# A change to a kernel

A Trainium2 kernel in Tile. Each change is traced through the code before it is run; then its result is given, and at the end why.

## The inputs

From the reference program:

~~~python
D_MODEL = 1024
BATCH = 1
SEQ = 2048
DEPTH = 1
CHUNK = 64
N_MIXERS = 4
N_HEADS = 16
HEAD_DIM = D_MODEL // N_HEADS
SB_BLOCK = 128
GMLP_BLOCK = 128
GMLP_WIDTH = 2 * D_MODEL
GMLP_GROUPS = 8
CONV_WIDTH = 3
BAND_CHUNKS = 8
REL_CLIP = 128
D_FF = -(-8 * D_MODEL // (3 * 256)) * 256
EPS = 1e-6
kernel_name = "hybrid_chunk_causal_trunk"
_drawn_inputs = setup_inputs
def setup_inputs(seed: int = 0) -> dict:
    key = jax.random.key(seed)
    ks = jax.random.split(key, 21)
    na, nb, ncv, nd = (_n_layers_of(m) for m in range(N_MIXERS))
    D = D_MODEL
    nrm = lambda k, shape: jax.random.normal(k, shape, jnp.float32)
    return {
        "x": nrm(ks[0], (BATCH, SEQ, D)),
        "c": nrm(ks[1], (BATCH, D)),
        "ada_w": _dense(ks[2], (DEPTH, D, 6 * D), D, 0.5),
        "ada_b": 0.02 * nrm(ks[3], (DEPTH, 6 * D)),
        "norm_g": 1.0 + 0.1 * nrm(ks[4], (DEPTH, 4, D)),
        "ffn_w_in": _dense(ks[5], (DEPTH, D, 2 * D_FF), D),
        "ffn_w_out": _dense(ks[6], (DEPTH, D_FF, D), D_FF),
        "sb_w_qkv": _dense(ks[7], (na, D, 3 * D), D),
        "sb_w_o": _dense(ks[8], (na, D, D), D),
        "sg_w_in": _dense(ks[9], (nb, D, 2 * GMLP_WIDTH), D),
        "sg_ln_g": 1.0 + 0.1 * nrm(ks[10], (nb, GMLP_WIDTH)),
        "sg_w_s": _dense(ks[11], (nb, GMLP_GROUPS, GMLP_BLOCK, GMLP_BLOCK), GMLP_BLOCK),
        "sg_bias": 1.0 + 0.1 * nrm(ks[12], (nb, GMLP_GROUPS, GMLP_BLOCK)),
        "sg_w_out": _dense(ks[13], (nb, GMLP_WIDTH, D), GMLP_WIDTH),
        "sc_w_in": _dense(ks[14], (ncv, D, 3 * D), D),
        "sc_conv_w": _dense(ks[15], (ncv, CONV_WIDTH, D), CONV_WIDTH),
        "sc_w_out": _dense(ks[16], (ncv, D, D), D),
        "cb_w_qkv": _dense(ks[17], (nd, D, 3 * D), D),
        "cb_rel_bias": 0.5 * nrm(ks[18], (nd, N_HEADS, 2 * REL_CLIP + 1)),
        "cb_w_o": _dense(ks[19], (nd, D, D), D),
    }
def setup_inputs(seed=0):
    import zlib
    import numpy as np
    out = dict(_drawn_inputs(seed))
    spreads = {}
    factors = {}
    for name, (base, spread) in spreads.items():
        noise = np.random.default_rng([zlib.crc32(name.encode()), seed]).standard_normal(out[name].shape)
        drawn = base * np.exp(spread * noise) if base else spread * noise
        out[name] = __import__('jax').numpy.asarray(drawn.astype(out[name].dtype))
    for name, factor in factors.items():
        out[name] = (out[name] * factor).astype(out[name].dtype)
    return out
~~~

## The kernel

This version passes the check below. Parts that the changes do not touch are left out, as marked.

~~~python
from contextlib import ExitStack
from itertools import count
import concourse.bass as bass
import concourse.tile as tile
from concourse import mybir
from concourse.masks import make_identity
from concourse._compat import with_exitstack
F32 = mybir.dt.float32
F32R = mybir.dt.float32r
AF = mybir.ActivationFunctionType
ALU = mybir.AluOpType
PSUM = bass.MemoryType.PSUM
DRAM = bass.MemoryType.DRAM
P = 128
D = 1024
S = 2048
KC = D // P
NH = 16
HD = 64
NPAIR = NH // 2
BT = 512
NB = S // BT
FF = 2816
FC = FF // P
EPS = 1e-6
QK_SCALE = HD ** -0.5
PARKED = (1, 0)
STEPS = [(p, b) for p in range(NPAIR) for b in range(NB)]
STEPS.insert(1, STEPS.pop(STEPS.index(PARKED)))
EARLY = STEPS[:2]
VGAP = 2
BY_COLUMNS = 1
def value_halves(p, b):
    if p == NPAIR - 1 or (p, b) == PARKED:
        return []
    if p == 0 or (p, b) == (2, PARKED[1]):
        return [0, 1]
    return [p % 2 ^ 1]
def value_group(p):
    return (p + 1) // 2
def slices_of(p, b):
    return 2 * KC + KC * len(value_halves(p, b)) + VGAP
SLICES = [0, 0] + [slices_of(p, b) for p, b in STEPS[2:]]
# ... lines 44 to 46 left out
def needs():
    weight = 0.0
    for p in range(NPAIR):
        for b in range(NB):
            at = STEPS.index((p, b)) if (p, b) != PARKED else STEPS.index((p, 1)) - 1
            yield weight, sum(SLICES[: at + 1]) + 1 + MARGIN
            weight += 8 * (b + DIAG_WEIGHT)
def pace_points():
    hull = [(0.0, AHEAD)]
    for point in list(needs())[2:]:
        while len(hull) > 1:
# ... lines 58 to 60 left out
            hull.pop()
        hull.append(point)
    return hull
PACE = pace_points()
def pace(weight):
    for (w0, n0), (w1, n1) in zip(PACE, PACE[1:]):
        if weight <= w1:
            break
# ... lines 69 to 75 stand in the diff
    [("av", 9), ("score", 0), ("proj", 0), ("turn", 6), ("turn", 5),
     ("sig", 0), ("stick", 0), ("high", 6), ("low", 6)],
    [("av", 9), ("score", 0), ("proj", 0), ("high", 6), ("low", 6), ("sig", 0), ("stick", 0)],
]
LATE_FROM, LATE_STEP = 120, 2
SPLIT_FROM, SPLIT_STEP = 160, 4
WO_STEP = 3
OUT_BEFORE = 28
H2_STEP = 3
BY_FEATURES = (1, 3)
X_AT = {
    (2, 1, 4): [("square", 2, 0)],
    (2, 1, 5): [("square", 2, 1)],
    (2, 1, 6): [("square", 2, 2)],
    (2, 1, 7): [("square", 2, 3), ("scale", 2, 0), ("scale", 2, 1)],
    (2, 0, 0): [("scale", 2, 2), ("load", 3)],
# ... lines 92 to 99 left out
}
NORM_AT = {
    None: [], 1: [],
    2: [(0, 6), (2, 2), (3, 2), (3, 4), (3, 6)],
# ... lines 104 to 113 stand in the diff
        for tag, gap in PLACES:
            if gap:
                pool = ctx.enter_context(tc.tile_pool(name=f"gap_{tag}", bufs=1))
                self.of[f"gap_{tag}"] = pool
                tc.nc.vector.memset(pool.tile([P, gap // 4], F32, name=f"gap_{tag}"), 0.0)
            self.of[tag] = ctx.enter_context(tc.tile_pool(name=f"at_{tag}", bufs=1))
        self.rest = ctx.enter_context(tc.tile_pool(name="rest", bufs=1))
    def tile(self, shape, dtype, name, tag, bufs):
        return self.of.get(tag, self.rest).tile(shape, dtype, name=name, tag=tag, bufs=bufs)
@with_exitstack
def hybrid_trunk_kernel(
# ... lines 125 to 137 left out
    wv: bass.AP,
# ... lines 139 to 142 left out
):
    nc = tc.nc
    const = ctx.enter_context(tc.tile_pool(name="const", bufs=1))
    dram = ctx.enter_context(tc.tile_pool(name="dram", bufs=1, space=DRAM))
# ... lines 147 to 163 left out
    gate_rows = dram.tile([2, P, D], F32, name="gate_rows")
    q_park = dram.tile([P, 2, BT], F32, name="q_park")
    k_park = dram.tile([P, 2, BT], F32, name="k_park")
    v_s = {
        (p, b): dram.tile([P, 4, 2, 2, HD], F32, name=f"v_s{p}_{b}")
        for p in range(NPAIR) for b in range(NB) if (p, b) != EARLY[0]
    }
    h_s = [dram.tile([P, KC, 2, BT], F32, name=f"h_s{b}") for b in range(NB)]
    o_s = [dram.tile([2, NPAIR, P, BT], F32, name=f"o_s{b}") for b in range(NB)]
    wo_s = [dram.tile([P, KC, 2, BT], F32, name=f"wo_s{half}") for half in range(2)]
    x1_s = dram.tile([S, D], F32, name="x1_s")
    h2_s = [dram.tile([P, KC, BT], F32, name=f"h2_s{b}") for b in range(NB)]
    h2_t = [dram.tile([P, 4, KC // 2, BT], F32, name=f"h2_t{s}") for s in range(NB // 2)]
    act_s = {
        (product, s): dram.tile([P, 4, FC // 2, P], F32, name=f"act_s{product}_{s}")
        for product in range(1, 8) for s in range(NB // 2)
# ... lines 180 to 182 left out
        nc.scalar.activation(junk, src, AF.Square, accum_out=ssq)
# ... lines 184 to 189 left out
        nc.tensor.matmul(acc, lhs[0], rhs[0], start=first, stop=False, **kw)
        nc.tensor.matmul(acc, lhs[0], rhs[1], start=False, stop=False, **kw)
        nc.tensor.matmul(acc, lhs[1], rhs[0], start=False, stop=last, **kw)
    att = Places(ctx, tc)
    zps = ctx.enter_context(tc.tile_pool(name="zps", bufs=3, space=PSUM))
# ... lines 195 to 201 left out
    weights, keys, values, queries = {}, {}, {}, {}
# ... lines 203 to 209 left out
        hl = att.tile([P, 2, KC, P], F32R, name=f"w{p}_{t}", tag="wkq", bufs=BUFS["wkq"])
# ... lines 211 to 213 left out
    def load_value_weights(g, half, tag="wraw"):
# ... lines 215 to 218 left out
        hl = att.tile([P, 2, KC // 2, 2 * P], F32R, name=f"wv{g}_{half}", tag="wv", bufs=BUFS["wv"])
# ... lines 220 to 224 left out
        hl = value_weights(g, half)
# ... lines 226 to 253 left out
    def ada_done(seg, ps, which, ks=slice(0, KC)):
# ... lines 255 to 265 left out
    def late_modulation(segs, tag, n, ahead, waits, pool, ptag, acc_tag="tmp", rows_tag="wraw", settle=3, pace=1, inside=None):
        chunks = [(seg, half, k0) for seg in segs for half in range(2) for k0 in range(0, KC, n)]
        loaded = []
        def load():
            if len(loaded) < len(chunks):
                loaded.append(ada_load(*chunks[len(loaded)], n, tag, BUFS[tag]))
        for _ in range(ahead):
            load()
        for at, (seg, half, k0) in enumerate(chunks):
            if ahead == 0 or at == 0:
                if ahead == 0:
                    load()
                for _ in range(waits):
                    yield
            if k0 == 0:
                acc = att.tile([P, BT], F32, name=f"aacc{seg}_{half}", tag=acc_tag, bufs=BUFS[acc_tag])
            for i in range(n):
                ada_add(acc, loaded[at], k0, i, k0 + i == 0)
                for _ in range(pace):
                    yield
            if ahead:
                load()
            if k0 + n < KC:
                continue
# ... lines 290 to 293 left out
            for _ in range(settle):
                yield
            while inside and slice_at[0] not in inside:
                yield
            ps = pool.tile([P, BT], F32, name=f"ap{seg}_{half}", tag=ptag)
            if seg in (2, 5):
                nc.tensor.matmul(ps, ones, acc, start=True, stop=True)
                nc.vector.tensor_tensor(rows[:, 0], ps, rows[:, 0], op=ALU.add)
# ... lines 302 to 307 left out
            yield
    x_tiles, x_norm, x_rstd, x_cols, x_row = {}, {}, {}, {}, {}
    x_places = {}
    def x_load(b, *which, tag="v"):
        for i in which or range(4):
            r0 = b * BT + i * P
            if b == 3 and i > 1:
                if i == 2:
                    x_places[b] = att.tile([P, 2, D], F32, name=f"x{b}_{i}", tag="qt", bufs=BUFS["qt"])
                tok = x_places[b][:, i % 2]
            else:
                tok = att.tile([P, D], F32, name=f"x{b}_{i}", tag=tag, bufs=BUFS[tag])
            nc.sync.dma_start(tok, x[r0 : r0 + P])
            x_tiles[b, i] = tok
    def cols_load(b, *which):
        for m in which or range(KC // 2):
            cols = att.tile([P, 2, BT], F32, name=f"xc{b}_{m}", tag="kt", bufs=BUFS["kt"])
            nc.sync.dma_start(cols, xt[b // 2, :, 2 * m : 2 * m + 2])
            x_cols[b, 2 * m], x_cols[b, 2 * m + 1] = cols[:, 0], cols[:, 1]
    def x_square(b, i):
        junk = x_tiles[b, i]
        if b == 0:
            junk = x_norm[b, i] = att.tile([P, D], F32, name=f"xn{b}_{i}", tag="kt", bufs=BUFS["kt"])
        elif b == 2:
            if i == 0:
                x_places["junk"] = att.tile([P, D], F32, name=f"xj{b}", tag="v", bufs=BUFS["v"])
            junk = x_places["junk"]
        x_rstd[b, i] = rms_scale(att, x_tiles[b, i], f"n0_{b}_{i}", junk=junk)
    def x_scale(b, i):
        tok = x_tiles.pop((b, i))
        if b > 0:
            x_norm[b, i] = tok
        nc.vector.tensor_scalar(x_norm[b, i], tok, x_rstd.pop((b, i)), None, op0=ALU.mult)
    def x_spread(b, i):
        nc.vector.tensor_scalar(x_tiles[b, i][:, :P], ones, x_rstd.pop((b, i)), None, op0=ALU.mult)
    def x_share(b):
        pool, tag = (tps, "t") if b < 2 else (accps, "acc")
        pt = pool.tile([P, BT], F32, name=f"xr{b}", tag=tag)
        for i in range(4):
            tok = x_tiles.pop((b, i))
            nc.tensor.transpose(pt[:, i * P : (i + 1) * P], tok[:, :P], ident)
        x_row[b] = pt
        if b > 1:
            x_row[b] = att.tile([P, BT], F32, name=f"xv{b}", tag="tmp", bufs=BUFS["tmp"])
            nc.scalar.copy(x_row[b], pt)
    x_do = {
        "load": lambda b: x_load(b, tag="wraw"), "cols": cols_load, "square": x_square, "scale": x_scale,
# ... lines 355 to 374 left out
    def modulate(hl, b, k):
        gain, add = g_eff[:, 0, k : k + 1], mod[:, 0, k : k + 1]
        if b not in BY_FEATURES:
            u = att.tile([P, BT], F32, name=f"hf{b}_{k}", tag="tmp", bufs=BUFS["tmp"])
            nc.scalar.activation(u, x_turn(b, k), AF.Identity, bias=add, scale=gain)
            nc.vector.tensor_copy(hl[:, 0], u)
            nc.vector.tensor_tensor(hl[:, 1], u, f32(hl[:, 0]), op=ALU.subtract)
            return
        u = x_cols.pop((b, k))
        if k % 2 == 0 or b == 1:
            nc.scalar.activation(hl[:, 0], u, AF.Identity, bias=add)
            nc.vector.scalar_tensor_tensor(
                hl[:, 1], u, add, f32(hl[:, 0]), op0=ALU.add, op1=ALU.subtract
            )
        else:
            nc.scalar.activation(u, u, AF.Identity, bias=add, scale=gain)
# ... lines 391 to 403 stand in the diff
            return
        if k % 2 == 0:
            ht = att.tile([P, 2, 2, BT], F32R, name=f"ht0_{b}_{k // 2}", tag="ht", bufs=BUFS["ht"])
            norm_h.setdefault(b, []).extend([ht[:, 0], ht[:, 1]])
            norm_tile[b] = ht
        for ahead in range(0 if k == 0 else k + 2, min(k + 3, KC)):
            scale_cols(b, ahead)
        modulate(norm_h[b][k], b, k)
        if k % 2 == 1:
            out_of = h_s[b][:, k - 1 : k + 1], f32(norm_tile[b])
            if b == 1 and k < 4:
# ... lines 415 to 421 stand in the diff
        for e in range(2):
            for part in range(2):
                nc.sync.dma_start(
                    f32(kt[part * HD : (part + 1) * HD, e]), k_park[e * HD : (e + 1) * HD, part]
                )
        qt = att.tile([P, 2, 2, BT], F32R, name=f"qt{p}_{b}", tag="qt", bufs=BUFS["qt"])
        for e in range(2):
            for half in range(2):
                nc.sync.dma_start(
                    f32(qt[half * HD : (half + 1) * HD, e]), q_park[e * HD : (e + 1) * HD]
                )
        v = att.tile([P, 4, 2, 2, HD], F32R, name=f"v{p}_{b}", tag="v", bufs=BUFS["v"])
        nc.sync.dma_start(f32(v), v_s[p, b])
        keys[p, b], queries[p, b], values[p, b] = kt, qt, v
    def project(at):
        p, b = STEPS[at]
        begun = at < 2
        parked = (p, b) == PARKED
# ... lines 440 to 446 stand in the diff
                    first_norm(1, 2 + (t == 0))
                return first_acc[p, t]
            acc = accps.tile([P, BT], F32, name=f"pj{p}_{b}_{t}", tag="acc")
            for k in range(KC):
                if t == 1 and p == 0:
                    first_norm(b, NORM_IN_KEYS[b].get(k, KC))
                for what, *which in X_AT.get((at, t, k), []):
                    x_do[what](*which)
# ... lines 455 to 460 stand in the diff
                else:
                    value_product(acc, value_group(p), h, t - 2, k)
                slice_at[0] = k
                yield
            return acc
        halves_of_v = value_halves(p, b)
        def ready_weights(t, k):
            first_v = t > 1 and t - 2 == halves_of_v[0]
            if b == NB - 1 and p + 1 < NPAIR:
# ... lines 470 to 475 left out
                if first_v and k == 1:
                    split_weights(p + 1, 0)
                if t == 3 and k == 4 and p + 2 < NPAIR:
                    load_value_weights(p // 2 + 1, 0)
            if STEPS[at - 1] == (p - 1, NB - 1) and p % 2 == 1 and p + 1 < NPAIR:
# ... lines 481 to 485 left out
                    split_value_weights(value_group(p), 1)
        def split(acc, tag):
            place = "wraw" if parked else "qkn"
            hl = att.tile([P, 2, BT], F32R, name=f"{tag}n{p}_{b}", tag=place, bufs=BUFS[place])
            nc.scalar.copy(hl[:, 0], acc)
            nc.vector.tensor_tensor(hl[:, 1], acc, f32(hl[:, 0]), op=ALU.subtract)
            return hl
        closing = (p, b) == (NPAIR - 1, NB - 1)
# ... lines 494 to 502 stand in the diff
            kt = att.tile([P, 2, BT], F32R, name=f"kt{p}_{b}", tag="kt", bufs=BUFS["kt"])
            for e in range(2):
                for part in range(2):
                    nc.sync.dma_start(
                        f32(kt[part * HD : (part + 1) * HD, e]), f32(n[e * HD : (e + 1) * HD, part])
# ... lines 508 to 515 stand in the diff
                nc.sync.dma_start(*out_of)
        else:
            qt = att.tile([P, 2, 2, BT], F32R, name=f"qt{p}_{b}", tag="qt", bufs=BUFS["qt"])
            for e in range(2):
                for half in range(2):
                    nc.sync.dma_start(
                        f32(qt[half * HD : (half + 1) * HD, e]), f32(n[e * HD : (e + 1) * HD])
# ... lines 523 to 534 stand in the diff
            for pair in range(2):
                nc.sync.dma_start(
                    v_s[2 * value_group(p) + pair, b][:, 2 * half : 2 * half + 2], f32(vn[:, :, pair])
# ... lines 538 to 560 stand in the diff
        for qb in range(NB)
        for e in range(2)
        for sc in range(qb, -1, -1)
    ]
    def projections():
        for at in range(len(STEPS)):
            yield from project(at)
# ... lines 568 to 577 left out
    def score(i, r):
        p, e, qb, sc = units[i]
# ... lines 580 to 589 left out
    def sigmoids(i, r):
        z = scores.pop((i, r))
        p, e, qb, sc = units[i]
# ... lines 593 to 603 left out
    def break_sticks(i, r):
        p, e, qb, sc = units[i]
        left, rest, a, n = sticks.pop((i, r))
        rev = slice(n - 1, None, -1)
        if sc == qb:
            nc.vector.tensor_tensor_scan(
                rest[:, rev], left[:, rev], begin[:, BT - n : BT][:, rev],
                initial=0.0, op0=ALU.mult, op1=ALU.add,
# ... lines 612 to 623 left out
    def turn(i, j):
        p, e, qb, sc = units[i]
# ... lines 626 to 636 left out
        hl = att.tile([P, 2, BT], F32R, name=f"aT{i}_{j}", tag="aT", bufs=BUFS["aT"])
# ... lines 638 to 640 left out
        hl, t0 = halves[i, j]
# ... lines 642 to 647 left out
        hl, t0 = halves.pop((i, j))
        if sc == qb and j == 0:
            accs[p, e, qb] = accps.tile([P, BT], F32, name=f"o{p}_{e}_{qb}", tag="acc")
        acc = accs[p, e, qb]
# ... lines 652 to 658 left out
            o = att.tile([P, BT], F32, name=f"os{p}_{e}_{qb}", tag="tmp", bufs=BUFS["tmp"])
# ... lines 660 to 666 left out
    def row_load(m):
# ... lines 668 to 676 left out
        for seg in range(2):
            src = ada_cols_first[seg] if m == BY_COLUMNS else ada_rows[m - (m > BY_COLUMNS), seg]
# ... lines 679 to 701 left out
    K_HALVES = [slice(0, KC // 2), slice(KC // 2, KC)]
    def weights_load(half, *which):
        ks = K_HALVES[half]
        for of in which:
# ... lines 706 to 713 left out
    def weights_high(half, *which):
        ks = K_HALVES[half]
        for of in which:
# ... lines 717 to 724 left out
                        att.tile([P, KC, P], F32R, name=f"w{p}_{t}_{j}", tag="aT", bufs=BUFS["aT"])
# ... lines 726 to 728 left out
                    hl = att.tile([P, 2, KC, P], F32R, name=f"w{p}_{t}", tag="wkq", bufs=BUFS["wkq"])
                    weights[p, t] = hl[:, 0], hl[:, 1]
            nc.scalar.copy(weights[p, t][0][:, ks], raws[p, t][:, ks])
    def weights_low(half, *which):
        ks = K_HALVES[half]
        for of in which:
# ... lines 735 to 756 left out
        t = att.tile([P, BT], F32, name=f"hf0_{m}", tag="tmp", bufs=BUFS["tmp"])
# ... lines 758 to 762 left out
    def high(m):
        if m % 2 == 0:
            ht = att.tile([P, 2, 2, BT], F32R, name=f"ht0_0_{m // 2}", tag="ht", bufs=BUFS["ht"])
# ... lines 766 to 769 left out
        hl = first_h[m]
# ... lines 771 to 778 left out
        for _ in range(n):
# ... lines 780 to 808 left out
    for half in range(2):
# ... lines 810 to 815 left out
    for half in range(2):
        nc.scalar.activation(c_rows[:, c_halves[half]], c_spread[half], AF.Sigmoid)
    for half in range(2):
# ... lines 819 to 829 left out
    first_acc = {
        of: accps.tile([P, BT], F32, name=f"pj0_0_{n}", tag="acc")
        for n, of in enumerate([(0, 1), (0, 0), ("v", 0)])
# ... lines 833 to 851 left out
    for n, of in enumerate([(1, 1), (1, 0), ("v", 1)]):
        first_acc[of] = zps.tile([P, BT], F32, name=f"pj1_0_{n}", tag="z")
# ... lines 854 to 939 left out
    late = late_modulation((2, 3, 4), "wraw", 2, 0, 3, accps, "acc", inside=range(2, 5))
# ... lines 941 to 943 left out
    def after(slices, fn, *args):
        tasks.append((now + slices, next(serial), fn, args))
# ... lines 946 to 963 left out
    HALVES = [slice(0, BT), slice(BT, D)]
    def mean_square(ssq, tag):
        ms = att.tile([P, 1], F32, name=f"{tag}_ms", tag="rms_ms", bufs=4)
        nc.vector.tensor_scalar(ms, ssq[0], 1.0 / D, EPS, op0=ALU.mult, op1=ALU.add)
        ms2 = att.tile([P, 1], F32, name=f"{tag}_ms2", tag="rms_ms2", bufs=4)
        nc.vector.scalar_tensor_tensor(ms2, ssq[1], 1.0 / D, ms, op0=ALU.mult, op1=ALU.add)
# ... lines 970 to 972 left out
    def sum_squares(src, tag):
        junk = att.tile([P, BT], F32, name=f"{tag}_junk", tag="tmp", bufs=BUFS["tmp"])
        ssq = att.tile([P, 1], F32, name=f"{tag}_ssq", tag="rms_ssq", bufs=10)
        nc.scalar.activation(junk, src, AF.Square, accum_out=ssq)
        return ssq
    x1_tiles, x1_norm, y_ps, y_gated, y_ssq, y_rstd = {}, {}, {}, {}, {}, {}
    def x1_load(b, i):
        r0 = b * BT + i * P
        xt = att.tile([P, D], F32, name=f"xr{b}_{i}", tag="aT", bufs=BUFS["aT"])
        nc.sync.dma_start(xt, x[r0 : r0 + P])
        x1_tiles[b, i] = xt
    def y_square(b, i, half):
        acc = y_ps.pop((b, i, half))
        y_ssq[b, i, half] = sum_squares(acc, f"y{b}_{i}_{half}")
        if (b, half) == (0, 0):
# ... lines 988 to 994 stand in the diff
        y_gated[b, i, half] = t
    y_held = {}
    def y_gate(i):
        t = y_gated[0, i, 0]
        nc.vector.tensor_tensor(t, t, gate[0], op=ALU.mult)
    def y_norm(b, i):
        y_rstd[b, i] = mean_square([y_ssq.pop((b, i, h)) for h in range(2)], f"y{b}_{i}")
    def x1_add(b, i):
        rstd, x1 = y_rstd.pop((b, i)), x1_tiles[b, i]
        for half, sl in enumerate(HALVES):
            nc.vector.scalar_tensor_tensor(
                x1[:, sl], y_gated.pop((b, i, half)), rstd, x1[:, sl], op0=ALU.mult, op1=ALU.add
# ... lines 1007 to 1009 left out
    def x1_square(b, i):
        ssq = [sum_squares(x1_tiles[b, i][:, sl], f"x1{b}_{i}_{h}") for h, sl in enumerate(HALVES)]
        y_rstd[b, i] = mean_square(ssq, f"x1{b}_{i}")
    def x1_scale(b, i):
        rstd, x1 = y_rstd.pop((b, i)), x1_tiles.pop((b, i))
        for half, sl in enumerate(HALVES):
# ... lines 1016 to 1018 left out
    def h2_turn(b, k):
# ... lines 1020 to 1025 left out
        full = att.tile([P, BT], F32, name=f"h2f{b}_{k}", tag="tmp", bufs=BUFS["tmp"])
        nc.scalar.activation(
            full, pt, AF.Identity, bias=shift[:, 1, k : k + 1], scale=g_eff[:, 1, k : k + 1]
        )
        nc.sync.dma_start(h2_s[b][:, k], full)
    o_parts, o_sum, o_split = {}, {}, {}
    def o_load(b, k):
        tag = "qt" if b else "wraw"
# ... lines 1034 to 1051 stand in the diff
        for half, sl in enumerate(HALVES):
            for k in range(KC):
                raw = att.tile([P, BT], F32, name=f"wor{half}_{k}", tag="tmp", bufs=BUFS["tmp"])
                nc.sync.dma_start(raw, wo[k][:, sl])
                yield
                yield
                hl = att.tile([P, 2, BT], F32R, name=f"wos{half}_{k}", tag="qkn", bufs=BUFS["qkn"])
                nc.scalar.copy(hl[:, 0], raw)
                nc.gpsimd.tensor_tensor(hl[:, 1], raw, f32(hl[:, 0]), op=ALU.subtract)
                yield
                nc.sync.dma_start(wo_s[half][:, k], f32(hl))
                yield
    def wo_load(half, k2, tag):
        hl = att.tile([P, 2, 2, BT], F32R, name=f"wo{half}_{k2}", tag=tag, bufs=BUFS[tag])
        nc.sync.dma_start(f32(hl), wo_s[half][:, 2 * k2 : 2 * k2 + 2])
        w_o[half, 2 * k2], w_o[half, 2 * k2 + 1] = hl[:, 0], hl[:, 1]
    def lead_in(first, end):
        for n in range(first, end + 3):
            if n < end:
                o_load(0, n)
            if first <= n - 2 < end:
                o_add(0, n - 2)
            if first <= n - 3 < end:
                o_prep(0, n - 3)
            yield
    def gate_load(which, tiles):
        for half, sl in enumerate(HALVES):
            tiles.append(att.tile([P, BT], F32, name=f"gate{which}_{half}", tag="w", bufs=BUFS["w"]))
            nc.sync.dma_start(tiles[half], gate_rows[which, :, sl])
    def out_projection(b):
        tiles = [(i, half) for i in range(4) for half in range(2)]
        if b in (0, NB - 1):
            tiles.sort(key=lambda t: t[1])
        for at, (i, half) in enumerate(tiles):
            y_ps[b, i, half] = bank("x", at % (4 if b else 2), f"y{b}_{i}_{half}")
            for k in range(KC):
                ts = slice(i * P, (i + 1) * P)
                mm3(
                    y_ps[b, i, half], (o_split[b, k][:, 0, ts], o_split[b, k][:, 1, ts]),
# ... lines 1091 to 1094 left out
                yield
            after(1, y_square, b, i, half)
            if half == 0:
                continue
# ... lines 1099 to 1101 left out
            held = LAST_HELD if (b, i) == (NB - 1, 3) else 0
# ... lines 1103 to 1107 left out
    def beside_out(b, n):
        first, step = (32, 3) if b == 0 else (0, 4)
        if b + 1 < NB and n >= first and (n - first) % step == 0 and (n - first) // step < KC + 3:
            at = (n - first) // step
            if at < KC:
                o_load(b + 1, at)
            if 2 <= at < KC + 2:
                o_add(b + 1, at - 2)
            if 3 <= at:
                o_prep(b + 1, at - 3)
# ... lines 1118 to 1121 left out
        if 0 < b < NB - 1 and n % 16 == 8:
            x1_load(*divmod(4 * b + n // 16 + 1, 4))
        if b == NB - 2 and n >= 38 and (n - 38) % 4 == 0 and (n - 38) // 4 < H4:
            kt = (n - 38) // 4
            sums_load(0, kt)
            for at in range(4):
                after(10 + 2 * at, sums_make, 0, kt, at)
            after(20, sums_store, 0, kt)
        if b == NB - 1:
# ... lines 1131 to 1142 left out
            for product, add, split in ((1, 0, 33), (5, 34, 36), (6, 37, 41), (3, 40, 45), (7, 43, 0)):
                if n == add > 0:
# ... lines 1145 to 1154 left out
    ahead_of_wo = lead_in(0, 6)
    lead_from = 4 * units.index((NPAIR - 1, 0, 1, 1))
    first_out = None
    project_to(AHEAD - EAGER)
    for s in range(4 * len(units) + last):
        if s % 4 == 0 and s // 4 < len(units):
            p, e, qb, sc = units[s // 4]
            at = STEPS.index((p, qb)) if (p, qb) != PARKED else STEPS.index((p, 1)) - 1
# ... lines 1163 to 1167 left out
        if s >= lead_from and s % WO_STEP == 0:
            next(ahead_of_wo, None)
        if done == sum(SLICES):
            if first_out is None:
                first_out = out_projection(0)
                for k2, tag in enumerate(("ht", "ht", "ht", "ht")):
                    wo_load(1, k2, tag)
                for step in ahead_of_wo:
                    pass
                ahead_of_wo = lead_in(6, KC)
            elif s < 4 * len(units):
                next(ahead_of_wo, None)
            if s == 4 * len(units):
                gate_load(0, gate)
            if s >= 4 * len(units) - OUT_BEFORE:
                for _ in range(1 if s < 4 * len(units) else 3):
                    next(first_out, None)
        for stage, delay in ORDER_IN_SLOT[s % 2]:
            if stage == "proj":
                i = min(s // 4, len(units) - 1)
                weight += DIAG_WEIGHT if units[i][2] == units[i][3] else 1.0
                project_to(pace(weight) - max(0, EAGER - 1 - s))
            elif 0 <= s - delay < 4 * len(units):
                stages[stage](*divmod(s - delay, 4))
    H4 = KC // 2
    PRODUCTS = [1, 5, 6, 3, 7, 2, 4]
# ... lines 1194 to 1200 stand in the diff
    def sums_load(s, kt):
        if s == 0:
            tag = "qt" if kt < 3 else "wkq"
            t = att.tile([P, 4, BT], F32, name=f"ts{s}_{kt}", tag=tag, bufs=BUFS[tag])
            for j in range(2):
                nc.sync.dma_start(
                    t[:, 2 * j : 2 * j + 2],
                    h2_s[2 * s + j].rearrange("p (h k) t -> p k h t", h=2)[:, kt],
                )
            sums_t[s, kt] = [t[:, i] for i in range(4)]
            return
        sums_t[s, kt] = []
        for j in range(2):
            t = att.tile([P, 2, BT], F32, name=f"ts{s}_{kt}_{j}", tag="aT", bufs=BUFS["aT"])
            nc.sync.dma_start(t, h2_s[2 * s + j].rearrange("p (h k) t -> p k h t", h=2)[:, kt])
            sums_t[s, kt] += [t[:, 0], t[:, 1]]
    def sums_make(s, kt, at):
        lo0, hi0, lo1, hi1 = sums_t[s, kt]
        to, a, b, op = [
            (hi1, hi1, lo1, ALU.subtract), (lo1, lo1, lo0, ALU.subtract),
            (lo0, hi1, lo0, ALU.add), (hi0, hi0, lo0, ALU.subtract),
        ][at]
        nc.vector.tensor_tensor(to, a, b, op=op)
    def sums_store(s, kt):
        for i, t in enumerate(sums_t.pop((s, kt))):
            nc.sync.dma_start(h2_t[s][:, i, kt], t)
    def right_source(s, product, k2):
        lo, hi = slice(2 * k2, 2 * k2 + 2), slice(H4 + 2 * k2, H4 + 2 * k2 + 2)
# ... lines 1229 to 1233 left out
    def right_alloc(s, m):
        tags = RIGHT_TAGS[m]
        if len(tags) == 2:
            right_parts[s, m] = [
                att.tile([P, 2, BT], F32R, name=f"r{s}_{m}_{j}", tag=t, bufs=BUFS[t])
                for j, t in enumerate(tags)
# ... lines 1240 to 1243 left out
    def right_load(s, m):
        product, k2 = PRODUCTS[m // 2], m % 2
        src = right_source(s, product, k2)
        right_alloc(s, m)
        for j, hl in enumerate(right_parts[s, m]):
            nc.sync.dma_start(f32(hl[:, 1]), src[:, j])
    def right_split(s, m):
        product, k2 = PRODUCTS[m // 2], m % 2
        for j, hl in enumerate(right_parts.pop((s, m))):
            raw = f32(hl[:, 1])
            nc.scalar.copy(hl[:, 0], raw)
            nc.vector.tensor_tensor(hl[:, 1], raw, f32(hl[:, 0]), op=ALU.subtract)
            right[s, product, 2 * k2 + j] = hl
    groups = [(s, f if s == 0 else FC - 1 - f) for s in range(NB // 2) for f in range(FC)]
    left_raw, left_sum, left_pair, left = {}, {}, {}, {}
    def left_load(n):
        for t, tag in enumerate(("wraw", "qkn")):
# ... lines 1261 to 1263 left out
    def left_add(n, product):
        g, u = left_raw[n, 0], left_raw[n, 1]
        g_lo, g_hi, u_lo, u_hi = g[:, :H4], g[:, H4:], u[:, :H4], u[:, H4:]
        a, b, op = {
            5: lambda: (u_lo, u_hi, ALU.add),
            6: lambda: (left_sum[n, 5], g_lo, ALU.subtract),
            3: lambda: (g_hi, left_sum[n, 6], ALU.subtract),
            7: lambda: (g_lo, u_lo, ALU.subtract),
        }[product]()
        t = att.tile([P, H4, P], F32, name=f"ls{n}_{product}", tag="tmp", bufs=BUFS["tmp"])
        nc.vector.tensor_tensor(t, a, b, op=op)
        left_sum[n, product] = t
    def left_split(n, product):
        pair = next(i for i, ps in enumerate(PAIRS) if product in ps)
        j = PAIRS[pair].index(product)
        if j == 0:
            tag = "wv" if (n, pair) == (0, 0) else "ht"
            left_pair[n, pair] = att.tile(
                [P, 2, 2, H4, P], F32R, name=f"l{n}_{pair}", tag=tag, bufs=BUFS[tag]
            )
        hl = left_pair[n, pair][:, j]
        g, u = left_raw[n, 0], left_raw[n, 1]
        src = {1: g[:, :H4], 2: g[:, H4:], 4: u[:, H4:]}.get(product)
        if src is None:
            src = left_sum.get((n, product))
        nc.scalar.copy(hl[:, 0], src)
        nc.vector.tensor_tensor(hl[:, 1], src, f32(hl[:, 0]), op=ALU.subtract)
        left[n, product] = hl
    GO = FC // 2
    OUT_PRODUCTS = [1, 2, 5, 6, 4, 7, 3]
    out_steps = [(at, s, i) for at in range(7) for s in range(NB // 2) for i in range(4)]
# ... lines 1295 to 1297 left out
    def a_load(m):
        at, s, i = out_steps[m]
        src = act_s[OUT_PRODUCTS[at], s][:, i]
        parts = [
            att.tile([P, 2, n, P], F32R, name=f"ol{m}_{t}", tag=t, bufs=BUFS[t])
            for t, n in (("qt", GQ), ("aT", GO - GQ))
        ]
        nc.sync.dma_start(f32(parts[0][:, 1]), src[:, :GQ])
        nc.sync.dma_start(f32(parts[1][:, 1]), src[:, GQ:])
        left_out[m] = parts
    def a_split(m):
        for hl in left_out[m]:
            nc.scalar.copy(hl[:, 0], f32(hl[:, 1]))
            nc.gpsimd.tensor_tensor(hl[:, 1], f32(hl[:, 1]), f32(hl[:, 0]), op=ALU.subtract)
    def block(which):
        return "eo".index(which[0]), "cd".index(which[1])
    def b_load(at, g, which):
        par, half = block(which)
# ... lines 1316 to 1318 left out
    def chain_tile(version, g):
        if g < 8 and g % 2 == 0:
            tag = ("wraw", "qkn")[g // 2 % 2]
            t = att.tile([P, 2, BT], F32, name=f"ch{version}_{g}", tag=tag, bufs=BUFS[tag])
            chain[g], chain[g + 1] = t[:, 0], t[:, 1]
        elif g >= 8:
            chain[g] = att.tile([P, BT], F32, name=f"ch{version}_{g}", tag="tmp", bufs=BUFS["tmp"])
    def chain_load(version, g, which):
        chain_tile(version, g)
        par, half = block(which)
        nc.sync.dma_start(chain[g], wout[half, g, :, par])
    def chain_make(at, g):
        raw = out_raw.pop((at, g))
        a, b = (raw, chain[g]) if OUT_PRODUCTS[at] in (6, 4) else (chain[g], raw)
# ... lines 1333 to 1339 stand in the diff
        right_out[at, g] = hl
    for b in range(NB):
        if b == 1:
            nc.scalar.activation(spare, mhalf, AF.Silu)
# ... lines 1344 to 1346 left out
    def keep(src, name, tag):
        t = att.tile([P, BT], F32, name=name, tag=tag, bufs=BUFS[tag])
        nc.scalar.copy(t, src)
        return t
    def put_act(product, s, f, src):
        nc.sync.dma_start(act_s[product, s][:, :, f // 2], src.rearrange("p (i t) -> p i t", i=4))
    acts = {}
    def act_sum(s, f, name):
        a, b, op = {
            "S1": ("1e", "1o", ALU.add), "S3": ("0e", "1e", ALU.subtract),
            "S2": ("S1", "0e", ALU.subtract), "S4": ("0o", "S2", ALU.subtract),
# ... lines 1358 to 1380 left out
    def taken(n, product, banks_of):
# ... lines 1382 to 1389 left out
        elif product == 3:
            gate1 = got[n, 6]
            nc.vector.tensor_tensor(gate1, y, gate1, op=ALU.add)
            nc.scalar.activation(gate1, gate1, AF.Silu)
        elif product == 7:
            up1 = got[n, 5]
            nc.vector.tensor_tensor(up1, x, up1, op=ALU.add)
        elif product == 2:
            gate0 = got[n, 1]
            nc.vector.tensor_tensor(gate0, w, gate0, op=ALU.add)
            nc.scalar.activation(gate0, gate0, AF.Silu)
            gate1, up1 = got.pop((n, 6)), got.pop((n, 5))
            tag = "a" if n else "aT"
# ... lines 1403 to 1421 left out
    for n, (s, f) in enumerate(groups):
# ... lines 1423 to 1425 left out
        for at, product in enumerate(PRODUCTS):
            acc = banks_of[{1: 0, 6: 0, 7: 0, 4: 0, 5: 1, 3: 1, 2: 2}[product]]
            for k in range(H4):
# ... lines 1429 to 1446 left out
                if s == 0 and 4 <= f < 4 + 2 * H4:
                    kt, second = divmod(f - 4, 2)
# ... lines 1449 to 1472 left out
    def take(m, acc, sl=slice(0, BT)):
        at, s, i = out_steps[m]
# ... lines 1475 to 1481 left out
        for to, add in {
            2: [(1, 0)], 5: [(2, 0)], 6: [(0, 0), (2, 2)], 4: [(0, 0)], 7: [(0, 0), (3, 2)], 3: [(2, 2)],
        }[product]:
            nc.vector.tensor_tensor(t[:, to, sl], acc, t[:, add, sl], op=ALU.add)
    ROW = {0: (1, 2), 1: (0, 3)}
    def end_square(s, i, j, half, sl=slice(0, BT)):
        n = sl.stop - sl.start
        junk = att.tile([P, BT], F32, name=f"ej{s}_{i}_{j}_{half}_{sl.start}", tag="a", bufs=BUFS["a"])
        ssq = att.tile([P, 1], F32, name=f"es{s}_{i}_{j}_{half}_{sl.start}", tag="rms_ssq", bufs=10)
        src = totals[s, i][:, ROW[j][half], sl]
# ... lines 1492 to 1494 left out
    def end_mean(s, i, j):
        parts = end_ssq[s, i, j]
# ... lines 1497 to 1512 left out
        for half, sl in enumerate(HALVES):
# ... lines 1514 to 1519 left out
        for half, sl in enumerate(HALVES):
# ... lines 1521 to 1552 left out
    for at in range(7):
# ... lines 1554 to 1556 left out
    for m, (at, s, i) in enumerate(out_steps):
        product = OUT_PRODUCTS[at]
        parts = [slice(0, BT)] if m + 1 < len(out_steps) else [slice(0, BT // 2), slice(BT // 2, BT)]
# ... lines 1560 to 1597 left out
def kernel(**inputs):
# ... lines 1599 to 1626 left out
    for name, a in laid.items():
        a = np.ascontiguousarray(a)
        arrays[f"in_{name}"] = a
        args.append(
            nc.dram_tensor(f"in_{name}", a.shape, mybir.dt.from_np(a.dtype), kind="ExternalInput").ap()
        )
    args.append(nc.dram_tensor("out", (S, D), F32, kind="ExternalOutput").ap())
# ... lines 1634 to 1637 left out
~~~

## The check

Each version is built for the chip and then run in the instruction-level simulator with its race detector on. The run must end, and the outputs must be finite and agree with the reference within bounds. A version can fail by a data race, a semaphore race, a deadlock, NaN or inf, wrong values, a read of memory that it has not written, or a refusal by the build. The simulator fills memory that was never written with NaN and refuses most reads of bytes that still belong to an earlier tile. Tile gives a tile its slot at its first write; tiles of one tag take their slots in the order in which the code first writes them, while other ready work may be reordered; a deadlock over slots is found when the kernel is built.

## Change 1, to the kernel above

~~~diff
--- before.py
+++ after.py
@@ -69,7 +69,7 @@
     return n0 + (weight - w0) * (n1 - n0) / (w1 - w0)
 EAGER = 12
 BUFS = {
-    "ht": 5, "wkq": 2, "wv": 2, "qt": 3, "kt": 7, "v": 7, "aT": 4, "qkn": 2, "wraw": 2,
+    "ht": 5, "wkq": 2, "wv": 2, "qt": 3, "kt": 7, "v": 6, "vn": 1, "aT": 4, "qkn": 2, "wraw": 2,
     "tmp": 4, "w": 3, "a": 10,
 }
 ORDER_IN_SLOT = [
@@ -104,10 +104,11 @@
     3: [(0, 4), (0, 7), (3, 2), (3, 4), (3, 6)],
 }
 NORM_IN_KEYS = {1: {0: 4, 1: 5, 2: 6, 3: 7}, 2: {0: 5, 1: 6, 3: 7}, 3: {0: 5, 1: 6, 3: 7}}
+H_FETCH_AT = [0, 2, 4, 6]
 LAST_HELD = 30
 def f32(ap):
     return ap.bitcast(F32)
-PLACES = [("ht", 64), ("qt", 0), ("v", 0), ("kt", 0), ("wkq", 0), ("wv", 0), ("aT", 0), ("wraw", 0), ("qkn", 0), ("tmp", 0), ("a", 0)]
+PLACES = [("ht", 64), ("qt", 0), ("v", 0), ("vn", 0), ("kt", 0), ("wkq", 0), ("wv", 0), ("aT", 0), ("wraw", 0), ("qkn", 0), ("tmp", 0), ("a", 0)]
 class Places:
     def __init__(self, ctx, tc):
         self.of = {}
@@ -391,13 +392,14 @@
             nc.scalar.copy(hl[:, 0], u)
             eng = nc.gpsimd if b == NB - 1 else nc.vector
             eng.tensor_tensor(hl[:, 1], u, f32(hl[:, 0]), op=ALU.subtract)
-    def h_load(p, b):
-        h = []
-        for k2 in range(KC // 2):
-            ht = att.tile([P, 2, 2, BT], F32R, name=f"ht{p}_{b}_{k2}", tag="ht", bufs=BUFS["ht"])
-            nc.sync.dma_start(f32(ht), h_s[b][:, 2 * k2 : 2 * k2 + 2])
-            h += [ht[:, 0], ht[:, 1]]
-        return h
+    fetched = {}
+    def h_fetch(p, b, k2):
+        h = fetched.setdefault((p, b), [])
+        if len(h) > 2 * k2:
+            return
+        ht = att.tile([P, 2, 2, BT], F32R, name=f"ht{p}_{b}_{k2}", tag="ht", bufs=BUFS["ht"])
+        nc.sync.dma_start(f32(ht), h_s[b][:, 2 * k2 : 2 * k2 + 2])
+        h += [ht[:, 0], ht[:, 1]]
     norm_h, norm_tile, held = {0: []}, {}, []
     def first_norm(b, k):
         if b is None or k >= KC:
@@ -415,7 +417,6 @@
                 held.append(out_of)
             else:
                 nc.sync.dma_start(*out_of)
-    first_v = []
     def unpark():
         p, b = PARKED
         kt = att.tile([P, 2, BT], F32R, name=f"kt{p}_{b}", tag="kt", bufs=BUFS["kt"])
@@ -440,7 +441,12 @@
         nb = STEPS[at + 1][1] if at + 1 < len(STEPS) and STEPS[at + 1][0] == 0 else None
         if STEPS[at] == (PARKED[0], 1):
             unpark()
-        h = norm_h[b] if p == 0 or parked else h_load(p, b)
+        if p > 0 and not parked:
+            for k2 in range(KC // 2):
+                h_fetch(p, b, k2)
+        h = norm_h[b] if p == 0 or parked else fetched.pop((p, b))
+        after_this = STEPS[at + 1] if at + 1 < len(STEPS) and STEPS[at + 1][0] > 0 else None
+        last_t = 2 + value_halves(p, b)[-1] if value_halves(p, b) else 0
         def product(t):
             if begun:
                 if at == 0:
@@ -455,6 +461,8 @@
                 if (t, k) in NORM_AT[nb]:
                     first_norm(nb, NORM_AT[nb].index((t, k)))
                 ready_weights(t, k)
+                if t == last_t and k in H_FETCH_AT and after_this:
+                    h_fetch(*after_this, H_FETCH_AT.index(k))
                 if t < 2:
                     w = weights[p, t]
                     mm3(acc, (w[0][:, k], w[1][:, k]), (h[k][:, 0], h[k][:, 1]), k == 0, k == KC - 1)
@@ -494,9 +502,10 @@
         if closing:
             wo_load(0, 0, "wv")
             wo_load(0, 1, "ht")
+            wo_load(0, 2, "wv")
         n = split((yield from product(1)), "k")
         if closing:
-            wo_load(0, 2, "wv")
+            wo_load(0, 3, "wkq")
         if parked:
             nc.sync.dma_start(k_park, f32(n))
         else:
@@ -508,8 +517,6 @@
                     )
             keys[p, b] = kt
         n = split((yield from product(0)), "q")
-        if closing:
-            wo_load(0, 3, "wkq")
         if parked:
             nc.sync.dma_start(q_park, f32(n))
             for out_of in held:
@@ -523,12 +530,15 @@
                     )
             queries[p, b] = qt
         if begun:
-            take_first_values(at)
+            take_values(0, at, first_acc["v", at])
             return
         for half in halves_of_v:
             acc = yield from product(2 + half)
+            if p == 0:
+                take_values(b, half, acc)
+                continue
             acc = acc.rearrange("p (n d) -> p n d", d=HD)
-            vn = att.tile([P, 2, 2, 2, 2, HD], F32R, name=f"vn{p}_{b}_{half}", tag="qkn", bufs=BUFS["qkn"])
+            vn = att.tile([P, 2, 2, 2, 2, HD], F32R, name=f"vn{p}_{b}_{half}", tag="vn", bufs=BUFS["vn"])
             to = vn.rearrange("p i q e a d -> p (i q e) a d")
             nc.scalar.copy(to[:, :, 0], acc)
             nc.vector.tensor_tensor(to[:, :, 1], acc, f32(to[:, :, 0]), op=ALU.subtract)
@@ -538,23 +548,24 @@
                 )
         for _ in range(VGAP):
             yield
-        v = att.tile([P, 4, 2, 2, HD], F32R, name=f"v{p}_{b}", tag="v", bufs=BUFS["v"])
-        nc.sync.dma_start(f32(v), v_s[p, b])
-        values[p, b] = v
-    def take_first_values(half):
-        acc = first_acc["v", half].rearrange("p (i q e d) -> p i q e d", q=2, e=2, d=HD)
+        if p > 0:
+            v = att.tile([P, 4, 2, 2, HD], F32R, name=f"v{p}_{b}", tag="v", bufs=BUFS["v"])
+            nc.sync.dma_start(f32(v), v_s[p, b])
+            values[p, b] = v
+    def take_values(b, half, acc):
+        acc = acc.rearrange("p (i q f) -> p i q f", q=2, f=P)
+        if half == 0:
+            for pair, tag in enumerate(("v", "vn")):
+                values[pair, b] = att.tile(
+                    [P, 4, 2, 2, HD], F32R, name=f"v{pair}_{b}", tag=tag, bufs=BUFS[tag]
+                )
         for pair in range(2):
-            if half == 0:
-                first_v.append(
-                    att.tile([P, 4, 2, 2, HD], F32R, name=f"v{pair}_0", tag="v", bufs=BUFS["v"])
-                )
-            to = first_v[pair][:, 2 * half : 2 * half + 2]
-            for i in range(2):
-                nc.scalar.copy(to[:, i, :, 0], acc[:, i, pair])
-                nc.vector.tensor_tensor(to[:, i, :, 1], acc[:, i, pair], f32(to[:, i, :, 0]), op=ALU.subtract)
+            src = acc[:, :, pair].rearrange("p i (e d) -> p i e d", d=HD)
+            to = values[pair, b][:, 2 * half : 2 * half + 2]
+            nc.scalar.copy(to[:, :, :, 0], src)
+            nc.vector.tensor_tensor(to[:, :, :, 1], src, f32(to[:, :, :, 0]), op=ALU.subtract)
         if half == 1:
-            values[EARLY[0]] = first_v[0]
-            nc.sync.dma_start(v_s[PARKED], f32(first_v[1]))
+            nc.sync.dma_start(v_s[1, b], f32(values.pop((1, b))))
     units = [
         (p, e, qb, sc)
         for p in range(NPAIR)
@@ -988,7 +999,7 @@
             if i % 2 == 0:
                 y_held[i] = att.tile([P, 2, BT], F32, name=f"yh{i}", tag="wraw", bufs=BUFS["wraw"])
             t = y_held[i - i % 2][:, i % 2]
-            nc.vector.tensor_copy(t, acc)
+            nc.scalar.copy(t, acc)
         else:
             t = att.tile([P, BT], F32, name=f"yt{b}_{i}_{half}", tag="a", bufs=BUFS["a"])
             nc.vector.tensor_tensor(t, acc, gate[half], op=ALU.mult)
@@ -1034,18 +1045,20 @@
         parts = att.tile([P, 2, BT], F32, name=f"op{b}_{k}", tag=tag, bufs=BUFS[tag])
         nc.sync.dma_start(parts, o_s[b][:, k].rearrange("a p t -> p a t"))
         o_parts[b, k] = parts
-    O_TAGS = [["kt"] * 3 + ["v"] * 3 + ["qkn"] * 2, ["kt"] * 4 + ["v"] * 4]
+    O_TAGS = [["kt"] * 3 + ["v"] * 3 + ["qkn"] * 2, ["kt"] * 4 + ["v"] * 3 + ["vn"]]
     def o_add(b, k):
         parts = o_parts.pop((b, k))
         o = att.tile([P, BT], F32, name=f"of{b}_{k}", tag="tmp", bufs=BUFS["tmp"])
-        nc.vector.tensor_tensor(o, parts[:, 0], parts[:, 1], op=ALU.add)
+        eng = nc.vector if b else nc.gpsimd
+        eng.tensor_tensor(o, parts[:, 0], parts[:, 1], op=ALU.add)
         o_sum[b, k] = o
     def o_prep(b, k):
         o = o_sum.pop((b, k))
         tag = O_TAGS[b % 2][k]
         hl = att.tile([P, 2, BT], F32R, name=f"ohl{b}_{k}", tag=tag, bufs=BUFS[tag])
         nc.scalar.copy(hl[:, 0], o)
-        nc.vector.tensor_tensor(hl[:, 1], o, f32(hl[:, 0]), op=ALU.subtract)
+        eng = nc.vector if b else nc.gpsimd
+        eng.tensor_tensor(hl[:, 1], o, f32(hl[:, 0]), op=ALU.subtract)
         o_split[b, k] = hl
     w_o, gate = {}, []
     def split_wo():
@@ -1194,7 +1207,7 @@
     PAIRS = [(1, 5), (6, 3), (7, 2), (4,)]
     RIGHT_TAGS = [
         ("kt", "kt"), ("kt", "v"), ("v", "v"), ("qt",), ("qt",), ("qt",),
-        ("kt", "kt"), ("kt", "kt"), ("v", "v"), ("v", "v"),
+        ("kt", "kt"), ("kt", "kt"), ("v", "v"), ("v", "vn"),
         ("wv",), ("wkq",), ("wkq",), ("wv",),
     ]
     sums_t = {}
@@ -1333,7 +1346,8 @@
         nc.vector.tensor_tensor(chain[g], a, b, op=ALU.subtract)
     def b_split(at, g):
         src = out_raw.pop((at, g)) if OUT_PRODUCTS[at] in (1, 2) else chain[g]
-        tag = "kt" if (at * GO + g) % 14 < 7 else "v"
+        n = (at * GO + g) % 14
+        tag = "kt" if n < 7 else "v" if n < 13 else "vn"
         hl = att.tile([P, 2, BT], F32R, name=f"b{at}_{g}", tag=tag, bufs=BUFS[tag])
         nc.scalar.copy(hl[:, 0], src)
         nc.vector.tensor_tensor(hl[:, 1], src, f32(hl[:, 0]), op=ALU.subtract)
~~~

### Trace

1. The diff in order:
 - `BUFS`: "v" 7→6, new "vn" 1. `PLACES` gains "vn". `H_FETCH_AT` is new.
 - `h_load` becomes `h_fetch` (tag "ht", 5 slots), called at the start of a step or during the previous step's last product.
 - Closing step: `wo_load(0, 2, "wv")` and `wo_load(0, 3, "wkq")` come one product earlier.
 - `take_values` serves all p = 0 blocks (tags "v" and "vn"). `vn` tiles move from "qkn" to "vn". The v reload now runs only for p > 0.
 - `y_square`: the held copy moves to ScalarE. `o_add`/`o_prep` with b = 0 move to GpSimd.
 - `O_TAGS[1]`, `RIGHT_TAGS` and `b_split` replace one "v" in seven by "vn". `O_TAGS[0]` keeps three "v".

2. Sizes. `[P,4,2,2,HD]`, `[P,2,2,2,2,HD]` and `[P,2,BT]` are each 1024 fp32, 4 KiB per partition. Six plus one slots equal the former seven, so space does not grow.

3. Does `take_values` put elements where the old path did? The accumulator is (i q e d). `acc[:, :, pair]` is [P,2,128], split into (e d) as [P,2,2,64]. `to[:, :, :, 0]` is [P,2,2,64] with steps 256, 128, 1. Half 0 fills blocks 0:2 and half 1 fills 2:4, matching `v_s[...][:, 2*half:2*half+2]`. ScalarE and VectorE both may read PSUM, and each instruction has one PSUM tensor input. The layout agrees.

4. Who writes `v_s` before each read? `v_s[1, b]` is stored at half 1 of (0, b). For b = 0 that is step 1, before `unpark` at (1,1); for b = 1..3 it comes before step (1, b). `v_s[0, b]` is neither written nor read. The pop of `(1, b)` is followed by a reload or by `unpark`. Closed.

5. Can "vn" with one slot block? Tile v1_0 is written at steps 0 and 1 and then stored. The next is v1_1, at (0,1) half 0. Step (2,0) makes two `vn` tiles, each needing only the previous one's stores. No reader of the older tile comes later in the code.

6. Prefetch in "ht". A middle trip, step (2,1): product order 1, 0, then t = 3, and `last_t` = 3. At k = 0 the fifth slot is used. At k = 2 the fetch needs the current tile 0, whose last read was k = 1 of t = 3; at k = 4 tile 1, and at k = 6 tile 2. For p = 7, `value_halves` is empty and `last_t` = 0, again the last product. Step 0 has `after_this` = (1,0), but `product` returns early for `begun`. Step (0,3) prefetches (1,1), whose held `h_s[1]` stores were issued at step 1. The `pop` always finds four fetches. Closed.

7. Closing loads. Group 3's value weights are last used at p = 6, so both "wv" slots free up for the two loads. "wkq" holds w(7,1) and w(7,0); after `product(1)` the first has no further reader. Whether `wo_s[0][:, 4:6]` is already written eight slices earlier rests on left-out lines.

8. Engines. GpSimd reads `parts` and `o` in SBUF and writes SBUF, which is legal; the Trainium skill's PSUM page bars GpSimd only from PSUM. `y_square`'s ScalarE copy from PSUM to SBUF is legal as well.

9. "v" in steady state with six slots. v(p,0..3) all live until the qb = 3 units of pair p; v(p+1,0) and v(p+1,1) fill the rest; v(p+1,2) waits for pair p's end. Its readers come after pair p, and nothing of pair p depends on it. That closes.

10. "v" at the end. `lead_in(0, 6)` begins at unit (7,0,1,1) and prepares k = 0..5; `O_TAGS[0]` gives kt to k = 0,1,2 and v to k = 3,4,5. Attention on pair 7 still holds v(7,0..3). The need is 4 + 3 = 7 slots, which equalled the old 7 and exceeds the new 6. "kt" needs 4 + 3 = 7 of 7 and still fits.

11. Does the seventh merely wait? Units of pair 7: (7,0,1,1) is index 2, and o_prep(0,5) falls at n = 8, about 24 slots later, near index 8. Block 3 begins at index 12, so v(7,3)'s load may be written on either side; the pace lines are partly left out.
 - If v(7,3) comes after `ohl0_5`: v(7,0..2) plus three `ohl` tiles fill six slots. v(7,3) then needs v(7,0), (7,1), (7,2) or an `ohl0` released. v(7,0..2) are read again in qb = 3 units, after v(7,3) in the same accumulation (sc runs 3 down to 0), and the `ohl0` tiles are read until i = 3 of `out_projection(0)`. That is a cycle.
 - If v(7,3) comes first: `ohl0_5` waits for the first release, v(7,3), whose last reader is the av of unit (7,1,3,3), about slot 4·len−4.

12. The second case, followed on. `out_projection(0)` starts at 4·len−28. y0 stops at k = 5. `y_square`'s `junk` (tag "tmp") for y0 is written in code before `os7_0_3` at about −7. Tag order makes `os7_0_3` wait for y0. The loop closes if TensorE keeps code order: y0 → ohl0_5 → v(7,3) → o7_1_3, whose matmuls are written after y0's k = 5. Whether it does rests on left-out lines, so this branch is likely, not proven.

13. Remaining places. `O_TAGS[1]`: v gets 3 for b = 0 plus 3 for b = 1, six, and one vn. `b_split`: 7 kt, 6 v, 1 vn in every 14. `RIGHT_TAGS` swaps one name. These balance with the new counts; `O_TAGS[0]` overlaps live attention values.

14. Weighing. Values, layouts, engines and prefetch close. The missing seventh "v" slot in the lead-in is a cycle outright in one ordering and a probable one in the other. It would appear as a slot deadlock when the kernel is built, ahead of any numeric check. The forecast is a deadlock, with doubt left by the left-out lines.

Verdict before the run: it deadlocks (chance of passing: 36 in 100).

### Result

The version deadlocked.

~~~text
DeadlockException: Deadlock detected!
Tile v7_3_17923 (needed by I-17924, InstDMACopy from kernel.py::553) is waiting for a slot of tag 'v' of pool 'at_v' (bufs=6); all of that tag's slots are held by ohl0_3_17533, ohl0_4_17614, ohl0_5_17694, v7_0_16390, v7_1_16849, v7_2_17353.
Tile op1_2_18910 (needed by I-18911, InstDMACopy from kernel.py::1046) is waiting for a slot of tag 'qt' of pool 'at_qt' (bufs=3); all of that tag's slots are held by op1_0_18866, op1_1_18884, qt7_3_17875.
If the tiles on a line above must be live at the same time, raise bufs= for their tag or give some of them another tag.
  line 1648, in kernel: with tile.TileContext(nc) as tc:
~~~

## Trying a fix

Steps 10 and 11, first ordering: the six slots of 'v' hold v7_0, v7_1, v7_2, ohl0_3, ohl0_4, ohl0_5, and v7_3 is the seventh. Block 0 alone must give one to 'vn', idle throughout pair 7; block 2 can keep three beside O_TAGS[1].

~~~diff
--- before.py
+++ after.py
@@ -1055,5 +1055,5 @@
     def o_prep(b, k):
         o = o_sum.pop((b, k))
-        tag = O_TAGS[b % 2][k]
+        tag = "vn" if (b, k) == (0, 3) else O_TAGS[b % 2][k]
         hl = att.tile([P, 2, BT], F32R, name=f"ohl{b}_{k}", tag=tag, bufs=BUFS[tag])
         nc.scalar.copy(hl[:, 0], o)
~~~

Tag 'v' then holds v7_0 to v7_3 with ohl0_4 and ohl0_5, exactly six; the last vn tile belongs to step (6,3). ohl1_7 also wants 'vn', but is prepared at n = 62 of out_projection(0), after ohl0_3's last read at n = 59. Blocks 1 to 3 need at most six 'v'. No space is added. The risk is a hidden second fault, chiefly the earlier wo_load calls against left-out split_wo pacing, or bounds in later phases. Chance of passing: 80 in 100.

The patched version passed the check.

The run confirms that no deadlock remains, and that the moved `wo_load` calls pass this check; no run tested them alone, and the version was not run on a chip. The patch cures the fault for the check and keeps the whole change. The counts n = 62 and n = 59 assume that the left-out call of `beside_out` numbers the yields from 0.

## Why change 1 failed

The deciding rule is that a tile waits for a slot of its own tag, and that tiles of one tag are first written in code order; it comes from the message and from Tile's stated behaviour. Before the change, `BUFS` gave "v" seven slots, just enough for four value tiles and the three of `O_TAGS[0]`. What keeps `out_projection(0)` from finishing first is not printed. The 'qt' line was likely a consequence, since it needed no patch.

On a chip. The build stops while the instructions are being ordered, so no program exists and nothing reaches a chip.

The trace in hindsight. Step 10 decided it, and step 11's first ordering is the one that occurred. One detail is false: step 1 says that `O_TAGS[1]` replaces one "v" in seven, but its list had four "v" and one of those became "vn"; the seven holds for `RIGHT_TAGS` and `b_split`. Step 13 counts `O_TAGS[1]` correctly, so the forecast is not touched.

Step 12 followed the other ordering, which did not occur here; it rested on left-out lines, and said so. Step 11 called the first ordering a cycle without showing what keeps `out_projection(0)` from finishing, a gap that the message does not explain. Step 7's doubt about `wo_s[0]` rested on left-out lines; the patched version keeps the earlier loads and passes, so they read nothing unwritten in the check.

To carry over. When a change takes a slot from one tag, add up every phase that uses that tag, including the hand-over where the next phase's tiles (`ohl0`) are written before the last tile of the old one (`v7_3`). Check whether each list naming the tag still fits; it need not be cut where the sum still fits, or where the wait for a slot ends without the waiting tile.
